# A change to a kernel

A Trainium2 kernel in raw Bass. Each change is traced through the code before it is run; then its result is given, and at the end why.

## The inputs

From the reference program:

~~~python
D_MODEL = 1024
BATCH = 1
SEQ = 1024
DEPTH = 1
MIX_WIDTH = D_MODEL
CONV_CH = MIX_WIDTH // 2
CONV_GROUPS = 8
CONV_WIDTH = 31
RWKV_HEAD = 64
RWKV_CH = MIX_WIDTH - CONV_CH
RWKV_HEADS = RWKV_CH // RWKV_HEAD
LORA_W = 32
LORA_A = 32
LORA_V = 32
LORA_G = 96
RWKV_IN = 3 * RWKV_CH + LORA_W + LORA_A + LORA_G
IN_COLS = 2 * CONV_CH + RWKV_IN
N_GROUPS = 4
EXPERTS_PER_GROUP = 8
N_EXPERTS = N_GROUPS * EXPERTS_PER_GROUP
TOP_K = 2
EXPERT_FF = 512
MOE_BLOCK = 512
PLE_DIM = 256
NORM_EPS = 1e-6
LN_EPS = 1e-5
GN_EPS = 64e-5
kernel_name = "hymba_conformer_rwkv7_hmoe"
~~~

The reference program's inputs, by name, type and shape:

~~~text
x: float32 [1, 1024, 1024]
p: float32 [1, 1, 1024, 256]
mix_norm: float32 [1, 1024]
w_in: float32 [1, 1024, 2720]
conv_w: float32 [1, 31, 512]
conv_b: float32 [1, 512]
conv_ln_g: float32 [1, 512]
conv_ln_b: float32 [1, 512]
rwkv_mu: float32 [1, 1696]
rwkv_w0: float32 [1, 512]
rwkv_w2: float32 [1, 32, 512]
rwkv_a0: float32 [1, 512]
rwkv_a2: float32 [1, 32, 512]
rwkv_g2: float32 [1, 96, 512]
rwkv_kk: float32 [1, 512]
rwkv_ka: float32 [1, 512]
rwkv_rk: float32 [1, 8, 64]
rwkv_gn_g: float32 [1, 512]
rwkv_gn_b: float32 [1, 512]
rwkv_v0: float32 [0, 512]
rwkv_v1: float32 [0, 512, 32]
rwkv_v2: float32 [0, 32, 512]
w_out: float32 [1, 1024, 1024]
ffn_norm: float32 [1, 1024]
router_group_w: float32 [1, 1024, 4]
router_group_b: float32 [1, 4]
router_expert_w: float32 [1, 4, 1024, 8]
router_expert_b: float32 [1, 4, 8]
expert_w_gate: float32 [1, 32, 1024, 512]
expert_w_up: float32 [1, 32, 1024, 512]
expert_w_down: float32 [1, 32, 512, 1024]
ple_norm: float32 [1, 1024]
ple_gate_w: float32 [1, 1024, 1024]
ple_proj_w: float32 [1, 256, 1024]
final_norm: float32 [1024]
~~~

## The kernel

This version passes the check below. Parts that the changes do not touch are left out, as marked.

~~~python
from contextlib import ExitStack
import numpy as np
import concourse.bass as bass
from concourse import mybir
F32 = mybir.dt.float32
BF16 = mybir.dt.bfloat16
I32 = mybir.dt.int32
U32 = mybir.dt.uint32
ALU = mybir.AluOpType
ACT = mybir.ActivationFunctionType
AX_X = mybir.AxisListType.X
P = 128
T = 1024
# ... lines 14 to 17 left out
PAIRS = 4
HD = 64
C = 64
NCH = T // C
TAPS = 31
G = 4
# ... lines 24 to 33 left out
LEVELS = (2, 4, 8, 16, 32)
# ... lines 35 to 58 left out
    both = lambda m: np.concatenate([m * (hj == 0), m * (hj == 1)], axis=1)
# ... lines 60 to 77 left out
class Chain:
    def __init__(self, eng, sem):
        self.eng, self.sem, self.base, self.n = eng, sem, 0, 0
    def link(self, ins):
        self.n += 1
        ins.then_inc(self.sem, 1)
        self.eng.wait_ge(self.sem, self.base + self.n)
    def enter(self, i, per):
        self.outer, self.per = self.base + self.n, per
        self.base, self.n = self.outer + i * per, 0
    def leave(self, count):
        assert self.n == self.per, (self.n, self.per)
        self.base, self.n = self.outer + count * self.per, 0
def program(nc, t):
    with ExitStack() as ctx:
        def sb(name, shape, dt=F32, where=ctx):
            return where.enter_context(nc.sbuf_tensor(name, shape, dt))
        def sem(name):
            return ctx.enter_context(nc.semaphore(name))
        ps = ctx.enter_context(nc.psum_tensor("ps", [P, 8, HALF], F32))
# ... lines 98 to 108 left out
        reset = sb("reset", [P, T], BF16)
# ... lines 110 to 113 left out
        PCH = sb("PCH", [P, NCH, PAIRS])
        def V(name, i=0, n=1, rows=P):
            return vec[0:rows, VCOL[name] + i:VCOL[name] + i + n]
        def VD(name, i):
            return vec[:, bass.ds(i + VCOL[name], 1)]
        def flat(x):
            return x[:, :, :].rearrange("p a c -> p (a c)")
        def flat2(x):
            return x.rearrange("p a b c -> p (a b c)")
        def twice(x):
            return x.unsqueeze(2).to_broadcast([P, PAIRS, 2, C])
        def over_pairs(m):
            return m.unsqueeze(1).to_broadcast([P, PAIRS, C])
        def over_pairs2(m):
            return m.rearrange("p (a c) -> p a c", a=2).unsqueeze(1).to_broadcast([P, PAIRS, 2, C])
        def K(name, n=None, rows=P):
            w = dict(_ccols)[name]
            return cst[0:rows, CCOL[name]:CCOL[name] + (n or w)]
        arena = sb("arena", [P, ARENA * 256])
        class Region:
            def __init__(self, kib):
                self.at = int(kib * 256)
            def take(self, *shape, rows=P):
                n = int(np.prod(shape))
                x = arena[0:rows, self.at:self.at + n]
                self.at += n
                assert self.at <= ARENA * 256
                if len(shape) == 1:
                    return x
                names = "abcde"[:len(shape)]
                return x.rearrange(f"p ({' '.join(names)}) -> p {' '.join(names)}",
                                   **{q: w for q, w in zip(names[1:], shape[1:])})
        m = Region(0)
        pk = m.take(NCH, PAIRS, 5, C)
        m = Region(80)
        uT = m.take(KT, T)
        wz = [m.take(KT * P) for s in range(3)]
        wa2 = m.take(P, rows=2 * 32)
        zr, zk, zv = (m.take(T + 1) for _ in range(3))
        zval = m.take(T)
        b_ld = m.take(T)
        b_e1 = m.take(T)
        b_c = m.take(T)
        b_a = m.take(T)
        b_rs = m.take(T)
        b_ks = m.take(T)
        b_t = m.take(T)
        b_kk = m.take(T)
        b_sq = m.take(T)
        lora_nrm = m.take(T)
        lora = lora_nrm[0:64, :]
        nrm = lora_nrm[64:66, :]
        wl = lora
        glu = m.take(TAPS - 1 + T)
# ... lines 168 to 187 stand in the diff
        squares = [hb[q] for q in (0, 1, 3, 4)]
        Ybd = m.take(NCH, 2, C)
        g2s = m.take(P, rows=96)
        bonesrk = m.take(P)
        gst = m.take(4, NCH)
        m = Region(0)
# ... lines 194 to 200 left out
        m = Region(160)
# ... lines 202 to 207 left out
        O1, O2, Os, slotm, rank, tbase = (m.take(TT, E) for _ in range(6))
        og, gl1, gl2 = (m.take(TT, G) for _ in range(3))
        esel, e2nd, o1, o2, ew = (m.take(TT, EPG) for _ in range(5))
        gmax, gtop, gsum, gp, m1, m2, etop, dm = (m.take(TT) for _ in range(8))
        cnt, nb, incl, excl = (m.take(E) for _ in range(4))
        ovc = m.take(OVF, E)
        ov = m.take(OVF + 1)
        m = Region(32)
# ... lines 216 to 221 left out
        m = Region(96)
# ... lines 223 to 227 left out
        m = Region(64)
        plew = m.take(KT, D)
        m = Region(96)
        projw = m.take(PLE // P, D)
        yg = [[m.take(D) for k in range(2)] for b in range(2)]
        hs, ns, ob, oq, th2 = ([m.take(D) for b in range(2)] for _ in range(5))
# ... lines 234 to 250 left out
        s_bdz = sem("s_bdz")
        s_bdx = [sem(f"s_bdx{b}") for b in range(2)]
        s_gram = [sem(f"s_gram{b}") for b in range(2)]
        s_turn = [sem(f"s_turn{b}") for b in range(2)]
# ... lines 255 to 260 stand in the diff
        s_ti = [sem(f"s_ti{b}") for b in range(2)]
        s_tt = [sem(f"s_tt{b}") for b in range(2)]
        s_scan = sem("s_scan")
        s_ru = sem("s_ru")
        s_s = sem("s_s"); s_y = sem("s_y")
        s_ti0 = [sem(f"s_ti0{b}") for b in range(2)]
        s_zero = sem("s_zero"); s_zf = sem("s_zf"); s_ycl = sem("s_ycl"); s_wout = sem("s_wout"); s_g2 = sem("s_g2")
# ... lines 268 to 285 left out
        NL = len(LEVELS)
        block = ctx.enter_context(nc.Block())
        @block.sync
        def _(sp):
# ... lines 290 to 299 left out
            with sp.Fori(1, TT // 2) as i:
# ... lines 301 to 306 left out
            with sp.Fori(0, PAIRS - 1) as j:
# ... lines 308 to 318 left out
                sp.dma_start(t["yconv"][j], yc[:, :]).then_inc(s_ycst, 16)
            for s in range(2):
                sp.wait_ge(s_zmm[s], 2 * PAIRS)
                sp.dma_start(wz[s][:, :], t["w_conv"][2 * (PAIRS - 1) + s]).then_inc(s_w[s], 16)
# ... lines 323 to 330 stand in the diff
            with sp.Fori(E, NBLK) as n:
                sp.dma_start(t["ybuf"][bass.ds(n * BLK, BLK), :], zero[:, :]).then_inc(s_zf, 16)
# ... lines 333 to 338 stand in the diff
                sp.wait_ge(s_gmm, p)
                sp.dma_start(g2s[:, :], t["g2"][p]).then_inc(s_g2, 16)
            sp.wait_ge(s_go, PAIRS)
            for b in range(2):
# ... lines 343 to 346 left out
            with sp.Fori(1, TT // 2) as i:
# ... lines 348 to 355 left out
            def block_rows(b, n):
                sp.dma_start(xb[b][:, :], t["xbuf"][bass.ds(n * BLK, BLK), :]).then_inc(s_xb[b], 16)
# ... lines 358 to 366 left out
            with sp.Fori(0, E // 2 - 1) as i:
# ... lines 368 to 376 left out
            with sp.Fori(0, OVF) as n:
                with sp.If(novf > n):
                    e = sp.value_load(ctl[0:1, bass.ds(n, 1)], min_val=0, max_val=E - 1)
# ... lines 380 to 382 left out
                    sp.dma_start(wg[0][:, :, :], t["wg"][bass.ds(e, 1)].rearrange("o (k p) f -> p (o k) f", p=P))\
                        .then_inc(s_wg[0], 16)
                    sp.dma_start(wu[0][:, :, :], t["wu"][bass.ds(e, 1)].rearrange("o (k p) f -> p (o k) f", p=P))\
                        .then_inc(s_wu[0], 16)
                    sp.wait_ge(s_dn, n + E)
                    sp.dma_start(wd[0][:, :, :], t["wd"][bass.ds(e, 1)].rearrange("o (k p) d -> p (o k) d", p=P))\
# ... lines 389 to 398 left out
            with sp.Fori(1, TT // 2) as i:
# ... lines 400 to 405 left out
        def _(pe):
            pe.sem_inc(s_zmm[2], 1)
            pe.wait_ge(s_const, 32)
            ident = K("ident")
            with pe.Fori(0, TT // 2) as i:
                for b in range(2):
                    pe.wait_ge(s_xn, 2 * i + b + 1)
                    pe.wait_ge(s_uT, 2 * i + b + 1)
                    for k in range(KT):
                        last = pe.transpose(ps[:, 2 * b + k // 4, (k % 4) * P:(k % 4 + 1) * P],
                                            xn[b][:, k * P:(k + 1) * P], ident)
# ... lines 417 to 430 left out
            with pe.Fori(0, PAIRS) as j:
# ... lines 432 to 448 left out
                for h in range(2):
                    last = pe.matmul(ps[64:66, 6 + h, :], K("sel2"), b_sq[:, h * HALF:(h + 1) * HALF],
# ... lines 451 to 459 left out
            pe.wait_ge(s_z[1], 2 * PAIRS + 1)
            pe.wait_ge(s_z[0], 2 * PAIRS + 1)
            def bank(b, q, w):
                return ps[:, 3 * b + q, 0:PAIRS * w].rearrange("p (a w) -> p a w", a=PAIRS)
# ... lines 464 to 503 stand in the diff
                        pe.wait_ge(s_ti[b], NL * i + lv + 1)
# ... lines 505 to 548 stand in the diff
            for h2 in range(2):
                for j in range(PAIRS):
                    last = pe.matmul(ps[:, 6 + h2, :], K("ones"), yconv[:, j, h2 * HALF:(h2 + 1) * HALF],
                                     start=(j == 0), stop=(j == PAIRS - 1))
            last.then_inc(s_lnm, 1)
            pe.wait_ge(s_lnc, PAIRS)
            for h2 in range(2):
                for j in range(PAIRS):
                    pe.wait_ge(s_lnsq, j + 1)
                    last = pe.matmul(ps[:, 6 + h2, :], K("ones"), squares[j][:, h2 * HALF:(h2 + 1) * HALF],
                                     start=(j == 0), stop=(j == PAIRS - 1))
            last.then_inc(s_lnq, 1)
            with pe.Fori(0, PAIRS) as p:
# ... lines 562 to 573 left out
                for n in range(NCH):
                    last = pe.matmul(ps[:, n // 8, (n % 8) * C:(n % 8 + 1) * C],
                                     Ybd[:, n, :, :].rearrange("p a c -> p (a c)"), K("istack"), start=True, stop=True)
# ... lines 577 to 581 left out
            with pe.Fori(0, TT // 2) as i:
# ... lines 583 to 591 left out
                for b in range(2):
# ... lines 593 to 595 left out
                    for k in range(KT):
                        last = pe.transpose(ps[:, 4 + k // 4, (k % 4) * P:(k % 4 + 1) * P], u2s[b][:, k * P:(k + 1) * P],
                                            ident)
# ... lines 599 to 605 left out
            pe.matmul(ps[:, 0, 0:TT * E], K("before"), flat(Os), start=True, stop=True)
            pe.matmul(ps[:, 1, 0:TT * E], K("ones"), flat(Os), start=True, stop=True).then_inc(s_cmm, 1)
            def turn_rows(n, b, q):
                pe.wait_ge(s_xb[b], 16 * q + 16)
                pe.wait_ge(s_xts, n + 1)
                for k in range(KT):
                    last = pe.transpose(ps[:, 4 + k // 4, (k % 4) * P:(k % 4 + 1) * P], xb[b][:, k * P:(k + 1) * P], ident)
# ... lines 613 to 664 left out
            def gate_tile(n, b, i):
# ... lines 666 to 672 left out
                for k in range(2):
                    last = pe.transpose(ps[:, 0, k * P:(k + 1) * P], pin[b][:, k * P:(k + 1) * P], ident)
# ... lines 675 to 687 left out
            with pe.Fori(0, TT // 2) as i:
# ... lines 689 to 691 left out
        def _(act):
            act.sem_inc(s_z[2], 1)
            act.sem_inc(s_y, 2)
# ... lines 695 to 697 left out
            with act.Fori(0, TT // 2) as i:
                mine.enter(i, 2)
                for b in range(2):
                    act.wait_ge(s_x[b], 16 * i + 16)
                    col = bass.ds(2 * i + b, 1)
                    mine.link(act.activation(b_e1[:, :], xin[b][:, 0:D], ACT.Square, accum_out=ssq[:, col]))
                    act.activation(std[:, col], ssq[:, col], ACT.Sqrt, scale=1.0 / D, bias=eps_rms[:, :]).then_inc(s_std, 1)
            mine.leave(TT // 2)
            def evac(s, n, out, func, rows=P, **kw):
                act.wait_ge(s_zmm[s], n + 1)
                act.activation(out, ps[0:rows, 2 * s:2 * s + 2, :].rearrange("p a c -> p (a c)"), func,
                               **kw).then_inc(s_z[s], 1)
            evac(0, 0, zr[0:64, 1:T + 1], ACT.Copy, 64)
            evac(1, 0, zk[0:96, 1:T + 1], ACT.Copy, 96)
# ... lines 712 to 716 left out
            with act.Fori(0, PAIRS) as j:
                act.wait_ge(s_dmm, j + 1)
                act.wait_ge(s_pair, j + 1)
                act.activation(b_ld[:, :], low, ACT.Tanh, scale=0.5, bias=w0h[:, bass.ds(j, 1)]).then_inc(s_dth, 1)
                evac(0, 2 * j + 1, zr[:, 1:T + 1], ACT.Copy)
                act.wait_ge(s_amm, j + 1)
                act.activation(b_a[:, :], low, ACT.Tanh, scale=0.5, bias=a0h[:, bass.ds(j, 1)]).then_inc(s_ath, 1)
                evac(1, 2 * j + 1, zk[:, 1:T + 1], ACT.Copy)
                evac(2, j + 1, zv[:, 1:T + 1], ACT.Copy)
# ... lines 726 to 731 left out
                act.activation(b_sq[:, :], b_kk[:, :], ACT.Square).then_inc(s_sq, 1)
                evac(0, 2 * j + 2, zval[:, :], ACT.Copy)
                act.wait_ge(s_ssmm, j + 1)
                act.activation(nrm[:, :], ps[64:66, 6:8, :].rearrange("p a c -> p (a c)"), ACT.Sqrt).then_inc(s_nrm, 1)
# ... lines 736 to 766 stand in the diff
            act.wait_ge(s_lnq, 1)
            act.activation(hb[2][:, :], low, ACT.Sqrt, scale=1.0 / 512, bias=eps_ln[:, :]).then_inc(s_lns, 1)
            lin, tnh = (hb[3], hb[0]), (hb[4], hb[1])
            for j in range(PAIRS):
# ... lines 771 to 773 left out
                act.activation(lin[j % 2][:, :], yconv[:, j, :], ACT.Identity, scale=lngh[:, j:j + 1],
# ... lines 775 to 777 left out
            with act.Fori(0, PAIRS) as p:
# ... lines 779 to 781 left out
                act.activation(gst[:, 2, :], gst[:, 1, :], ACT.Sqrt, scale=1.0 / HD, bias=eps_gn[:, :]).then_inc(s_gsd, 1)
# ... lines 783 to 785 left out
            with act.Fori(0, TT // 2) as i:
                mine.enter(i, 2)
                for b in range(2):
                    n = 2 * i + b
                    act.wait_ge(s_omm, n + 1)
                    tok = bass.ds(256 * i + P * b, P)
                    act.activation(yTs[b][:, 0:PAIRS, :], yconv[:, :, tok], ACT.Copy)
                    act.activation(yTs[b][:, PAIRS:KT, :], yT[:, :, tok], ACT.Copy).then_inc(s_yts, 1)
                for b in range(2):
                    n = 2 * i + b
                    act.wait_ge(s_h, n + 3)
                    mine.link(act.activation(osq[:, :], h[:, bass.ds(n, 1), :].rearrange("p o d -> p (o d)"), ACT.Square,
                                             accum_out=ssq2[:, bass.ds(n, 1)]))
                    act.activation(std2[:, bass.ds(n, 1)], ssq2[:, bass.ds(n, 1)], ACT.Sqrt, scale=1.0 / D,
                                   bias=eps_rms[:, :]).then_inc(s_sd2, 1)
                for b in range(2):
                    act.wait_ge(s_t2, 2 * i + b + 1)
                    act.activation(flat(u2T), ps[:, 4:6, :].rearrange("p a c -> p (a c)"), ACT.Copy).then_inc(s_u2T, 1)
            mine.leave(TT // 2)
            act.wait_ge(s_rte, 1)
            act.activation(flat(gl2), flat(gl2), ACT.Exp).then_inc(s_rta, 1)
# ... lines 807 to 813 left out
            def rows_turned(n):
                act.wait_ge(s_xtm, n + 1)
                act.activation(flat(xTs), ps[:, 4:6, :].rearrange("p a c -> p (a c)"), ACT.Copy).then_inc(s_xts, 1)
# ... lines 817 to 819 left out
            def hidden_turned(n):
                act.wait_ge(s_htm, n + 1)
                act.activation(flat(hTs), ps[:, 6, :], ACT.Copy).then_inc(s_hts, 1)
            def rows_out(n, b, q):
                act.wait_ge(s_dn, n + 1)
                act.wait_ge(s_yst[b], 16 * q + 16)
                act.activation(ys[b][:, :], ps[:, 2:4, :].rearrange("p a c -> p (a c)"), ACT.Copy).then_inc(s_ye, 1)
                act.wait_ge(s_ye, n + 2)
                act.dma_start(t["ybuf"][bass.ds(n * BLK, BLK), :], ys[b][:, :]).then_inc(s_yst[b], 16)
            rows_turned(0)
            hidden_tanh(0)
            with act.Fori(0, E // 2 - 1) as i:
# ... lines 832 to 844 left out
            with act.Fori(0, OVF) as m2:
# ... lines 846 to 858 left out
            def moe_norm(n, b):
                col = bass.ds(n, 1)
# ... lines 861 to 863 left out
            def embedding_turned(n):
                act.wait_ge(s_ptm, n + 1)
                act.activation(flat(pT), ps[:, 0, 0:PLE], ACT.Copy).then_inc(s_pT, 1)
            def gate_and_out(n, b):
                col = bass.ds(n, 1)
# ... lines 869 to 877 left out
            with act.Fori(0, TT // 2 - 1) as i:
                mine.enter(i, 4)
# ... lines 880 to 883 left out
            mine.leave(TT // 2 - 1)
# ... lines 885 to 890 left out
        def _(pool):
            pool.memset(glu[:, 0:TAPS - 1], 0.0).then_inc(s_pool, 1)
            pool.memset(reset[:, :], 1.0).then_inc(s_pool, 1)
            pool.wait_ge(s_pool, 2)
# ... lines 895 to 913 stand in the diff
                            pool.wait_ge(s_xmm[b], NL * i + lv - 1)
# ... lines 915 to 921 stand in the diff
                    pool.wait_ge(s_u2, 2 * i + b + 1)
                    pool.tensor_copy(u2[:, bass.ds(2 * i + b, 1), :].rearrange("p o d -> p (o d)"), u2s[b][:, :])\
                        .then_inc(s_u2c, 1)
            pool.wait_ge(s_slot, 2)
# ... lines 926 to 942 left out
        def _(dve):
# ... lines 944 to 955 left out
            with dve.Fori(0, TT // 2) as i:
                own.enter(i, 2)
                for b in range(2):
                    col = bass.ds(2 * i + b, 1)
# ... lines 960 to 962 left out
                for b in range(2):
                    dve.wait_ge(s_xT, 2 * i + b + 1)
                    for q in range(2):
                        gain = V("mixg", 4 * q, 4).unsqueeze(2).to_broadcast([P, 4, P])
                        last = dve.tensor_tensor(uT[:, 4 * q:4 * q + 4, bass.ds(256 * i + P * b, P)],
                                                 ps[:, 2 * b + q, :].rearrange("p (k c) -> p k c", k=4), gain, ALU.mult)
                    last.then_inc(s_uT, 1)
            own.leave(TT // 2)
# ... lines 971 to 973 left out
            def shift(z, out, mu, rows=P):
                own.link(dve.tensor_tensor(out, z[0:rows, 0:T], z[0:rows, 1:T + 1], ALU.subtract))
                return dve.scalar_tensor_tensor(out=out, in0=out, scalar=mu, in1=z[0:rows, 1:T + 1],
                                                op0=ALU.mult, op1=ALU.add)
            dve.wait_ge(s_z[0], 1)
            shift(zr, lora[:, :], V("mu_wa", rows=64), 64).then_inc(s_lora, 1)
            dve.wait_ge(s_z[1], 1)
            shift(zk, sg_lo[:, :], V("mu_g", rows=96), 96).then_inc(s_glo, 1)
# ... lines 982 to 984 left out
            def chunked(x):
                return x.rearrange("p (n c) -> p n c", c=C)
            with dve.Fori(0, PAIRS) as j:
                own.enter(j, 43)
                def packed(kind):
                    return pk[:, :, bass.ds(j, 1), kind, :].rearrange("p n o c -> p n (o c)")
# ... lines 991 to 1003 left out
                own.link(dve.tensor_tensor(b_t[:, :], zv[:, 0:T], zv[:, 1:T + 1], ALU.subtract))
                own.link(dve.scalar_tensor_tensor(out=packed(4), in0=chunked(b_t[:, :]), scalar=VD("mu_v", j),
                                                  in1=chunked(zv[:, 1:T + 1]), op0=ALU.mult, op1=ALU.add))
# ... lines 1007 to 1012 left out
                dve.tensor_copy(PCH[:, :, bass.ds(j, 1)], chunked(b_e1[:, :])[:, :, C - 1:C])
# ... lines 1014 to 1026 left out
                own.link(dve.scalar_tensor_tensor(out=glu[:, TAPS - 1:TAPS - 1 + T], in0=b_sq[:, :], scalar=1.0,
                                                  in1=zval[:, :], op0=ALU.add, op1=ALU.mult))
                dve.wait_ge(s_ycst, 16 * j + 16)
                def tap(s):
                    return convwh[:, bass.ds(j * TAPS + s, 1)]
                own.link(dve.tensor_scalar(yc[:, :], glu[:, 0:T], tap(0), VD("convb", j), ALU.mult, ALU.add))
                for s in range(1, TAPS):
                    ins = dve.scalar_tensor_tensor(out=yc[:, :], in0=glu[:, s:s + T], scalar=tap(s), in1=yc[:, :],
                                                   op0=ALU.mult, op1=ALU.add)
                    if s < TAPS - 1:
                        own.link(ins)
                ins.then_inc(s_yc, 1)
            own.leave(PAIRS)
# ... lines 1040 to 1082 stand in the diff
            own.link(dve.memset(Ybd[:, :, :, :], 0.0))
            low = ps[:, 6:8, :].rearrange("p a c -> p (a c)")
            dve.wait_ge(s_lnm, 1)
            for j in range(PAIRS):
                dve.scalar_tensor_tensor(out=yconv[:, j, :], in0=low, scalar=-1.0 / 512, in1=yconv[:, j, :],
# ... lines 1088 to 1092 left out
            for j in range(PAIRS):
                dve.tensor_tensor(yconv[:, j, :], yconv[:, j, :], hb[2][:, :], ALU.mult).then_inc(s_lnn, 1)
            lin, tnh = (hb[3], hb[0]), (hb[4], hb[1])
            for j in range(PAIRS):
                dve.wait_ge(s_lnt, 2 * j + 2)
                dve.scalar_tensor_tensor(out=yconv[:, j, :], in0=tnh[j % 2][:, :], scalar=1.0, in1=lin[j % 2][:, :],
# ... lines 1099 to 1102 left out
            with dve.Fori(0, PAIRS) as p:
                own.enter(p, 6)
                yv = Yall[:, :, bass.ds(p, 1), :].rearrange("p n o c -> p n (o c)")
                one = lambda kind: pk[:, :, bass.ds(p, 1), kind, :].rearrange("p n o c -> p n (o c)")
                wide = lambda x: x.unsqueeze(2).to_broadcast([x.shape[0], NCH, HD])
                own.link(dve.tensor_reduce(gst[:, 0, :], yv, AX_X, ALU.add))
                own.link(dve.tensor_scalar(gst[:, 0, :], gst[:, 0, :], -1.0 / HD, None, ALU.mult))
                dve.tensor_tensor(chunked(Yc[:, :]), yv, wide(gst[:, 0, :]), ALU.add).then_inc(s_gc, 1)
                dve.tensor_scalar(bonesrk[:, :], K("bones"), VD("rk", p), None, ALU.mult)
# ... lines 1112 to 1117 left out
                for h2 in range(2):
                    rows = slice(64 * h2, 64 * h2 + 64)
                    last = dve.tensor_tensor(Ybd[rows, :, h2, :], chunked(Yc[rows, :]), wide(gst[rows, 3, :]), ALU.mult)
# ... lines 1121 to 1127 left out
                dve.tensor_tensor(yT[:, bass.ds(p, 1), :].rearrange("p o d -> p (o d)"), b1[:, :], banks(4), ALU.mult)\
                    .then_inc(s_go, 1)
            own.leave(PAIRS)
# ... lines 1131 to 1133 left out
            with dve.Fori(0, TT // 2) as i:
                own.enter(i, 2)
                for b in range(2):
# ... lines 1137 to 1139 left out
                    dve.tensor_tensor(h[:, bass.ds(n, 1), :].rearrange("p o d -> p (o d)"), banks(2 * b), xo[b][:, :],
                                      ALU.add).then_inc(s_h, 1)
                for b in range(2):
                    n = 2 * i + b
                    dve.wait_ge(s_sd2, n + 1)
                    own.link(dve.reciprocal(rstd2[:, bass.ds(n, 1)], std2[:, bass.ds(n, 1)]))
# ... lines 1146 to 1169 left out
            four = lambda x: x.rearrange("p t (g e) -> p t g e", g=G)
# ... lines 1171 to 1181 left out
            dve.tensor_tensor(flat(Os), flat(O1), flat(O2), ALU.add).then_inc(s_rte, 1)
# ... lines 1183 to 1289 left out
def kernel(**inputs):
# ... lines 1291 to 1332 left out
    t["yconv"] = nc.dram_tensor("dr_yconv", (PAIRS, P, T), F32, kind="Internal").ap()
# ... lines 1334 to 1338 left out
~~~

## The check

Each version is built for the chip and then run in the instruction-level simulator with its race detector on. The run must end, and the outputs must be finite and agree with the reference within bounds. A version can fail by a data race, a semaphore race, a deadlock, NaN or inf, wrong values, a read of memory that it has not written, or a refusal by the build. The simulator fills memory that was never written with NaN and refuses most reads of bytes that still belong to an earlier tile.

## Change 1, to the kernel above

~~~diff
--- before.py
+++ after.py
@@ -168,20 +168,24 @@
         yc = m.take(T)
         xin = [zr, zk]
         xn = [zv, zval]
+        Yall = pk[:, :, :, 0, :]
         m = Region(80)
-        Yall = m.take(NCH, PAIRS, HD)
-        yconv = m.take(PAIRS, T)
-        bdx = [m.take(PAIRS * 5, 2, C) for b in range(2)]
-        ktb = [[m.take(PAIRS, P) for b in range(2)] for q in range(2)]
-        vtk = [m.take(PAIRS, HD) for b in range(2)]
-        aak, arb, ark = ([m.take(PAIRS, 2, C) for b in range(2)] for _ in range(3))
+        four = lambda *shape: [[m.take(*shape) for b in range(2)] for u in range(2)]
+        bdar = four(PAIRS * 2, 2, C)
+        bdbkv = [m.take(PAIRS * 3, 2, C) for b in range(2)]
+        btk, ktk = four(PAIRS, P), four(PAIRS, P)
+        vtk = four(PAIRS, HD)
+        aak, arb, ark = four(PAIRS, 2, C), four(PAIRS, 2, C), four(PAIRS, 2, C)
+        TiT2 = four(PAIRS, 2, C)
         LT = [m.take(PAIRS, C) for b in range(2)]
         Loff = [[m.take(PAIRS, 2, C) for q in range(2)] for b in range(2)]
-        Ti2, TiT2, X2 = ([m.take(PAIRS, 2, C) for b in range(2)] for _ in range(3))
+        Ti, Xc = ([m.take(PAIRS, C) for b in range(2)] for _ in range(2))
+        X2 = [m.take(PAIRS, 2, C) for b in range(2)]
         R, U, S0, S1, Stmp = (m.take(PAIRS, HD) for _ in range(5))
         S = [S0, S1]
         zero = m.take(D)
-        m = Region(112)
+        m = Region(96)
+        yconv = m.take(PAIRS, T)
         yT = m.take(PAIRS, T)
         wout = m.take(KT, D)
         hb = [m.take(T) for _ in range(5)]
@@ -255,6 +259,7 @@
         s_msk = [sem(f"s_msk{b}") for b in range(2)]
         s_tok = [sem(f"s_tok{b}") for b in range(2)]
         s_loff = [sem(f"s_loff{b}") for b in range(2)]
+        s_xc = [sem(f"s_xc{b}") for b in range(2)]
         s_xmm = [sem(f"s_xmm{b}") for b in range(2)]
         s_x2 = [sem(f"s_x2{b}") for b in range(2)]
         s_tmm = [sem(f"s_tmm{b}") for b in range(2)]
@@ -323,8 +328,6 @@
             sp.wait_ge(s_yc, PAIRS)
             sp.dma_start(t["yconv"][PAIRS - 1], yc[:, :]).then_inc(s_ycst, 16)
             sp.wait_ge(s_ycst, 16 * (PAIRS + 1))
-            for j in range(PAIRS):
-                sp.dma_start(yconv[:, j, :], t["yconv"][j]).then_inc(s_ycl, 16)
             sp.wait_ge(s_zero, 1)
             with sp.Fori(0, NBLK) as n:
                 sp.dma_start(t["xbuf"][bass.ds(n * BLK, BLK), :], zero[:, :]).then_inc(s_zf, 16)
@@ -333,6 +336,8 @@
             sp.wait_ge(s_zf, 16 * ZEROS)
             sp.wait_ge(s_y, NCH + 2)
             sp.wait_ge(s_s, NCH + 1)
+            for j in range(PAIRS):
+                sp.dma_start(yconv[:, j, :], t["yconv"][j]).then_inc(s_ycl, 16)
             sp.dma_start(g2s[:, :], t["g2"][0]).then_inc(s_g2, 16)
             sp.dma_start(wout[:, :, :], t["w_out"].rearrange("(k p) d -> p k d", p=P)).then_inc(s_wout, 16)
             with sp.Fori(1, PAIRS) as p:
@@ -464,40 +469,67 @@
             scan6 = ps[:, 6, 0:PAIRS * HD].rearrange("p (a w) -> p a w", a=PAIRS)
             scan6u = ps[:, 6, 256:512].rearrange("p (a w) -> p a w", a=PAIRS)
             scan7 = ps[:, 7, 0:PAIRS * HD].rearrange("p (a w) -> p a w", a=PAIRS)
-            def bd(b, p, kind):
-                return bdx[b][:, 5 * p + kind, :, :].rearrange("p a c -> p (a c)")
             def two(x, p):
                 return x[:, p, :, :].rearrange("p a c -> p (a c)")
-            pe.wait_ge(s_s, 1)
-            with pe.Fori(0, NCH // 2) as i:
-                for b in range(2):
-                    c = 2 * i + b
-                    ar = [pk[:, bass.ds(c, 1), p, 0:2, :].rearrange("p o a c -> p (o a c)") for p in range(PAIRS)]
+            def scan_r(i, u, b):
+                c = 2 * i + b
+                pe.wait_ge(s_tt[b], NL * i + NL)
+                pe.wait_ge(s_y, c + 2)
+                pe.wait_ge(s_s, c + 1)
+                for p in range(PAIRS):
+                    pe.matmul(scan6[:, p, :], two(bdar[u][b], 2 * p), S[b][:, p, :], start=True, stop=False)
+                    last = pe.matmul(scan6[:, p, :], two(aak[u][b], p), vtk[u][b][:, p, :], start=False, stop=True)
+                last.then_inc(s_scan, 1)
+            def scan_u(i, u, b):
+                pe.wait_ge(s_ru, 4 * i + 2 * b + 1)
+                for p in range(PAIRS):
+                    last = pe.matmul(scan6u[:, p, :], two(TiT2[u][b], p), R[:, p, :], start=True, stop=True)
+                last.then_inc(s_scan, 1)
+            def scan_sy(i, u, b):
+                pe.wait_ge(s_ru, 4 * i + 2 * b + 2)
+                for p in range(PAIRS):
+                    pe.matmul(scan7[:, p, :], btk[u][b][:, p, :], U[:, p, :], start=True, stop=False)
+                    last = pe.matmul(scan7[:, p, :], ktk[u][b][:, p, :], vtk[u][b][:, p, :], start=False, stop=True)
+                last.then_inc(s_scan, 1)
+                for p in range(PAIRS):
+                    pe.matmul(scan6[:, p, :], two(bdar[u][b], 2 * p + 1), S[b][:, p, :], start=True, stop=False)
+                    pe.matmul(scan6[:, p, :], two(arb[u][b], p), U[:, p, :], start=False, stop=False)
+                    last = pe.matmul(scan6[:, p, :], two(ark[u][b], p), vtk[u][b][:, p, :], start=False, stop=True)
+                last.then_inc(s_scan, 1)
+            def prepare(i, u, scan):
+                def step(f, b):
+                    if scan:
+                        f(i - 1, 1 - u, b)
+                for b in range(2):
+                    ar = [pk[:, bass.ds(2 * i + b, 1), p, 0:2, :].rearrange("p o a c -> p (o a c)") for p in range(PAIRS)]
                     pe.wait_ge(s_bdx[b], i + 1)
                     for p in range(PAIRS):
-                        last = pe.matmul(bank(b, 0, P)[:, p, :], bd(b, p, 2), ar[p], start=True, stop=True)
+                        last = pe.matmul(bank(b, 0, P)[:, p, :], two(bdbkv[b], 3 * p), ar[p], start=True, stop=True)
                     last.then_inc(s_gram[b], 1)
                     for p in range(PAIRS):
-                        last = pe.matmul(bank(b, 1, P)[:, p, :], bd(b, p, 3), ar[p], start=True, stop=True)
+                        last = pe.matmul(bank(b, 1, P)[:, p, :], two(bdbkv[b], 3 * p + 1), ar[p], start=True, stop=True)
                     last.then_inc(s_gram[b], 1)
                     for p in range(PAIRS):
-                        last = pe.transpose(bank(b, 2, P)[:, p, :], bd(b, p, 2), ident)
+                        last = pe.transpose(bank(b, 2, P)[:, p, :], two(bdbkv[b], 3 * p), ident)
                     last.then_inc(s_turn[b], 1)
+                step(scan_r, 0)
                 for b in range(2):
                     pe.wait_ge(s_msk[b], 3 * i + 2)
                     for p in range(PAIRS):
-                        last = pe.transpose(bank(b, 0, P)[:, p, :], bd(b, p, 3), ident)
+                        last = pe.transpose(bank(b, 0, P)[:, p, :], two(bdbkv[b], 3 * p + 1), ident)
                     last.then_inc(s_turn[b], 1)
                     pe.wait_ge(s_msk[b], 3 * i + 3)
                     for p in range(PAIRS):
-                        last = pe.matmul(bank(b, 1, HD)[:, p, :], bd(b, p, 4), K("istack"), start=True, stop=True)
+                        last = pe.matmul(bank(b, 1, HD)[:, p, :], two(bdbkv[b], 3 * p + 2), K("istack"),
+                                         start=True, stop=True)
                     last.then_inc(s_turn[b], 1)
                 for b in range(2):
                     pe.wait_ge(s_tok[b], 3 * i + 1)
                     pe.wait_ge(s_ti0[b], i + 1)
                     for p in range(PAIRS):
-                        last = pe.transpose(bank(b, 2, P)[:, p, :], two(TiT2[b], p), ident)
+                        last = pe.matmul(bank(b, 2, C)[:, p, :], two(TiT2[u][b], p), K("istack"), start=True, stop=True)
                     last.then_inc(s_tmm[b], 1)
+                step(scan_u, 0)
                 for lv in range(NL):
                     for b in range(2):
                         pe.wait_ge(s_loff[b], NL * i + lv + 1)
@@ -505,44 +537,36 @@
                         if lv == 0:
                             pe.wait_ge(s_tok[b], 3 * i + 3)
                         for p in range(PAIRS):
-                            last = pe.matmul(bank(b, 0, P)[:, p, :], two(Loff[b][lv % 2], p), two(Ti2[b], p),
+                            last = pe.matmul(bank(b, 0, C)[:, p, :], two(Loff[b][lv % 2], p), Ti[b][:, p, :],
                                              start=True, stop=True)
                         last.then_inc(s_xmm[b], 1)
+                    if lv < 3:
+                        step((scan_sy, scan_r, scan_sy)[lv], (0, 1, 1)[lv])
                     for b in range(2):
                         if lv > 0:
                             pe.wait_ge(s_tt[b], NL * i + lv)
-                        pe.wait_ge(s_x2[b], NL * i + lv + 1)
                         if lv < NL - 1:
+                            pe.wait_ge(s_xc[b], NL * i + lv + 1)
                             for p in range(PAIRS):
-                                last = pe.matmul(bank(b, 1, P)[:, p, :], two(TiT2[b], p), two(X2[b], p),
+                                last = pe.matmul(bank(b, 1, C)[:, p, :], two(TiT2[u][b], p), Xc[b][:, p, :],
                                                  start=True, stop=True)
                             last.then_inc(s_tmm[b], 1)
+                        pe.wait_ge(s_x2[b], NL * i + lv + 1)
                         for p in range(PAIRS):
-                            last = pe.matmul(bank(b, 2, P)[:, p, :], two(X2[b], p), two(TiT2[b], p),
+                            last = pe.matmul(bank(b, 2, P)[:, p, :], two(X2[b], p), two(TiT2[u][b], p),
                                              start=True, stop=True)
                         last.then_inc(s_tmm[b], 1)
-                for b in range(2):
-                    pe.wait_ge(s_tt[b], NL * i + NL)
-                    pe.wait_ge(s_y, 2 * i + b + 2)
-                    pe.wait_ge(s_s, 2 * i + b + 1)
-                    for p in range(PAIRS):
-                        pe.matmul(scan6[:, p, :], bd(b, p, 0), S[b][:, p, :], start=True, stop=False)
-                        last = pe.matmul(scan6[:, p, :], two(aak[b], p), vtk[b][:, p, :], start=False, stop=True)
-                    last.then_inc(s_scan, 1)
-                    pe.wait_ge(s_ru, 4 * i + 2 * b + 1)
-                    for p in range(PAIRS):
-                        last = pe.matmul(scan6u[:, p, :], two(TiT2[b], p), R[:, p, :], start=True, stop=True)
-                    last.then_inc(s_scan, 1)
-                    pe.wait_ge(s_ru, 4 * i + 2 * b + 2)
-                    for p in range(PAIRS):
-                        pe.matmul(scan7[:, p, :], ktb[0][b][:, p, :], U[:, p, :], start=True, stop=False)
-                        last = pe.matmul(scan7[:, p, :], ktb[1][b][:, p, :], vtk[b][:, p, :], start=False, stop=True)
-                    last.then_inc(s_scan, 1)
-                    for p in range(PAIRS):
-                        pe.matmul(scan6[:, p, :], bd(b, p, 1), S[b][:, p, :], start=True, stop=False)
-                        pe.matmul(scan6[:, p, :], two(arb[b], p), U[:, p, :], start=False, stop=False)
-                        last = pe.matmul(scan6[:, p, :], two(ark[b], p), vtk[b][:, p, :], start=False, stop=True)
-                    last.then_inc(s_scan, 1)
+                    if lv == 1:
+                        step(scan_u, 1)
+            pe.wait_ge(s_s, 1)
+            prepare(0, 0, False)
+            with pe.Fori(0, NCH // 4 - 1) as i:
+                prepare(2 * i + 1, 1, True)
+                prepare(2 * i + 2, 0, True)
+            prepare(NCH // 2 - 1, 1, True)
+            for b in range(2):
+                for f in (scan_r, scan_u, scan_sy):
+                    f(NCH // 2 - 1, 1, b)
             pe.wait_ge(s_y, NCH + 2)
             pe.wait_ge(s_s, NCH + 1)
             pe.wait_ge(s_ycl, 16 * PAIRS)
@@ -736,31 +760,52 @@
                 evac(1, 2 * j + 2, b_sq[:, :], ACT.Tanh, scale=0.5)
             def bank(b, q, w):
                 return ps[:, 3 * b + q, 0:PAIRS * w]
-            act.wait_ge(s_bdz, 2)
-            with act.Fori(0, NCH // 2) as i:
-                for b in range(2):
-                    act.wait_ge(s_y, 2 * i + b + 1)
+            def block_diagonal(i, u):
+                for b in range(2):
                     for hd in range(2):
                         rows = slice(64 * hd, 64 * hd + 64)
-                        src = pk[rows, bass.ds(2 * i + b, 1), :, :, :].rearrange("p o a k c -> p (o a k) c")
-                        last = act.activation(bdx[b][rows, :, hd, :], src, ACT.Copy)
+                        for out, kinds in ((bdar[u][b], slice(0, 2)), (bdbkv[b], slice(2, 5))):
+                            src = pk[rows, bass.ds(2 * i + b, 1), :, kinds, :].rearrange("p o a k c -> p (o a) k c")
+                            out = out.rearrange("p (a k) h c -> p a k h c", a=PAIRS)
+                            last = act.activation(out[rows, :, :, hd, :], src, ACT.Copy)
                     last.then_inc(s_bdx[b], 1)
+            def y_out(i, b):
+                act.wait_ge(s_scan, 8 * i + 4 * b + 4)
+                act.activation(Yall[:, bass.ds(2 * i + b, 1), :, :].rearrange("p o a c -> p (o a) c"),
+                               ps[:, 6, 0:PAIRS * HD].rearrange("p (a c) -> p a c", a=PAIRS), ACT.Copy).then_inc(s_y, 1)
+            def prepare(i, u, scan, more):
                 for b in range(2):
                     act.wait_ge(s_turn[b], 3 * i + 1)
-                    act.activation(flat(ktb[0][b]), bank(b, 2, P), ACT.Copy).then_inc(s_tok[b], 1)
+                    act.activation(flat(btk[u][b]), bank(b, 2, P), ACT.Copy).then_inc(s_tok[b], 1)
                 for b in range(2):
                     act.wait_ge(s_turn[b], 3 * i + 2)
-                    act.activation(flat(ktb[1][b]), bank(b, 0, P), ACT.Copy).then_inc(s_tok[b], 1)
+                    act.activation(flat(ktk[u][b]), bank(b, 0, P), ACT.Copy).then_inc(s_tok[b], 1)
                     act.wait_ge(s_turn[b], 3 * i + 3)
-                    act.activation(flat(vtk[b]), bank(b, 1, HD), ACT.Copy).then_inc(s_tok[b], 1)
+                    act.activation(flat(vtk[u][b]), bank(b, 1, HD), ACT.Copy).then_inc(s_tok[b], 1)
                 for lv in range(NL):
                     for b in range(2):
                         act.wait_ge(s_xmm[b], NL * i + lv + 1)
-                        act.activation(flat2(X2[b]), bank(b, 0, P), ACT.Copy).then_inc(s_x2[b], 1)
-                for b in range(2):
-                    act.wait_ge(s_scan, 8 * i + 4 * b + 4)
-                    act.activation(Yall[:, bass.ds(2 * i + b, 1), :, :].rearrange("p o a c -> p (o a c)"),
-                                   ps[:, 6, 0:PAIRS * HD], ACT.Copy).then_inc(s_y, 1)
+                        if lv < NL - 1:
+                            act.activation(flat(Xc[b]), bank(b, 0, C), ACT.Copy).then_inc(s_xc[b], 1)
+                        for hd in range(2):
+                            rows = slice(64 * hd, 64 * hd + 64)
+                            last = act.activation(X2[b][rows, :, hd, :],
+                                                  ps[rows, 3 * b, 0:PAIRS * C].rearrange("p (a c) -> p a c", a=PAIRS),
+                                                  ACT.Copy)
+                        last.then_inc(s_x2[b], 1)
+                    if scan and lv in (1, 3):
+                        y_out(i - 1, (lv - 1) // 2)
+                    if more and lv == 3:
+                        block_diagonal(i + 1, 1 - u)
+            act.wait_ge(s_bdz, 8)
+            block_diagonal(0, 0)
+            prepare(0, 0, False, True)
+            with act.Fori(0, NCH // 4 - 1) as i:
+                prepare(2 * i + 1, 1, True, True)
+                prepare(2 * i + 2, 0, True, True)
+            prepare(NCH // 2 - 1, 1, True, False)
+            for b in range(2):
+                y_out(NCH // 2 - 1, b)
             for j in range(PAIRS):
                 act.wait_ge(s_lnc, j + 1)
                 act.activation(squares[j][:, :], yconv[:, j, :], ACT.Square).then_inc(s_lnsq, 1)
@@ -895,19 +940,18 @@
             pool.memset(reset[:, :].rearrange("p (n c) -> p n c", c=C)[:, :, 0:1], 0.0).then_inc(s_pool, 1)
             pool.wait_ge(s_pair, PAIRS + 1)
             pool.wait_ge(s_ycst, 16 * (PAIRS + 1))
-            for b in range(2):
-                pool.memset(bdx[b][:, :, :, :], 0.0).then_inc(s_bdz, 1)
+            for x in bdar[0] + bdar[1] + bdbkv + X2:
+                pool.memset(x, 0.0).then_inc(s_bdz, 1)
             pool.memset(zero[:, :], 0.0).then_inc(s_zero, 1)
             pool.memset(S[0][:, :, :], 0.0).then_inc(s_s, 1)
-            pool.wait_ge(s_bdz, 2)
+            pool.wait_ge(s_bdz, 8)
             own = Chain(pool, s_pool)
             own.n = 3
-            with pool.Fori(0, NCH // 2) as i:
-                own.enter(i, 2)
+            def prepare(i, u):
                 for b in range(2):
                     pool.wait_ge(s_msk[b], 3 * i + 1)
-                    own.link(pool.tensor_tensor(TiT2[b], twice(LT[b][:, :, :]), over_pairs2(K("first2")), ALU.mult))
-                    pool.tensor_tensor(TiT2[b], TiT2[b], over_pairs2(K("ident")), ALU.add).then_inc(s_ti0[b], 1)
+                    own.link(pool.tensor_tensor(TiT2[u][b], twice(LT[b][:, :, :]), over_pairs2(K("first2")), ALU.mult))
+                    pool.tensor_tensor(TiT2[u][b], TiT2[u][b], over_pairs2(K("ident")), ALU.add).then_inc(s_ti0[b], 1)
                 for lv in range(NL):
                     for b in range(2):
                         if lv >= 2:
@@ -915,7 +959,11 @@
                         mask = cst[:, CCOL["levels2"] + lv * P:CCOL["levels2"] + (lv + 1) * P]
                         pool.tensor_tensor(Loff[b][lv % 2][:, :, :, :], twice(LT[b][:, :, :]), over_pairs2(mask),
                                            ALU.mult).then_inc(s_loff[b], 1)
-            own.leave(NCH // 2)
+            with pool.Fori(0, NCH // 4) as i:
+                own.enter(i, 4)
+                prepare(2 * i, 0)
+                prepare(2 * i + 1, 1)
+            own.leave(NCH // 4)
             pool.sem_inc(s_u2c, 2)
             with pool.Fori(0, TT // 2) as i:
                 for b in range(2):
@@ -1040,43 +1088,61 @@
             dve.wait_ge(s_ycst, 16 * (PAIRS + 1))
             def bank(b, q, w):
                 return ps[:, 3 * b + q, 0:PAIRS * w].rearrange("p (a w) -> p a w", a=PAIRS)
-            with dve.Fori(0, NCH // 2) as i:
-                own.enter(i, 2)
+            def scan_r(i, b):
+                dve.wait_ge(s_scan, 8 * i + 4 * b + 1)
+                dve.tensor_copy(flat(R), ps[:, 6, 0:256]).then_inc(s_ru, 1)
+            def scan_u(i, b):
+                dve.wait_ge(s_scan, 8 * i + 4 * b + 2)
+                dve.tensor_copy(flat(U), ps[:, 6, 256:512]).then_inc(s_ru, 1)
+            def scan_s(i, b):
+                dve.wait_ge(s_scan, 8 * i + 4 * b + 3)
+                own.link(dve.tensor_tensor(flat(Stmp), ps[:, 7, 0:256], flat(S[b]), ALU.add))
+                decay = PCH[:, bass.ds(2 * i + b, 1), :].rearrange("p o a -> p (o a)").unsqueeze(2)\
+                    .to_broadcast([P, PAIRS, HD])
+                dve.tensor_tensor(S[1 - b][:, :, :], Stmp[:, :, :], decay, ALU.mult).then_inc(s_s, 1)
+            def prepare(i, u, scan):
+                def step(f, b):
+                    if scan:
+                        f(i - 1, b)
                 for b in range(2):
                     dve.wait_ge(s_gram[b], 2 * i + 1)
                     g1, g2 = bank(b, 0, P), bank(b, 1, P)
                     dve.tensor_tensor(LT[b][:, :, :], g1[:, :, 0:C], over_pairs(K("strict")), ALU.mult)\
                         .then_inc(s_msk[b], 1)
-                    dve.tensor_tensor(arb[b][:, :, :, :], twice(g1[:, :, C:P]), over_pairs2(K("incl2")), ALU.mult)\
+                    dve.tensor_tensor(arb[u][b], twice(g1[:, :, C:P]), over_pairs2(K("incl2")), ALU.mult)\
                         .then_inc(s_msk[b], 1)
                     dve.wait_ge(s_gram[b], 2 * i + 2)
-                    dve.tensor_tensor(aak[b][:, :, :, :], twice(g2[:, :, 0:C]), over_pairs2(K("strict2")), ALU.mult)
-                    dve.tensor_tensor(ark[b][:, :, :, :], twice(g2[:, :, C:P]), over_pairs2(K("incl2")), ALU.mult)\
+                    dve.tensor_tensor(aak[u][b], twice(g2[:, :, 0:C]), over_pairs2(K("strict2")), ALU.mult)
+                    dve.tensor_tensor(ark[u][b], twice(g2[:, :, C:P]), over_pairs2(K("incl2")), ALU.mult)\
                         .then_inc(s_msk[b], 1)
+                step(scan_r, 0)
                 for b in range(2):
                     dve.wait_ge(s_tmm[b], 2 * NL * i + 1)
-                    dve.tensor_copy(flat2(Ti2[b]), ps[:, 3 * b + 2, :]).then_inc(s_ti[b], 1)
+                    dve.tensor_copy(Ti[b][:, :, :], bank(b, 2, C)).then_inc(s_ti[b], 1)
+                step(scan_u, 0)
                 for lv in range(NL):
+                    if lv == 2:
+                        step(scan_u, 1)
                     for b in range(2):
                         if lv < NL - 1:
                             dve.wait_ge(s_tmm[b], 2 * NL * i + 2 * lv + 2)
-                            dve.tensor_tensor(flat2(Ti2[b]), flat2(Ti2[b]), ps[:, 3 * b + 1, :], ALU.add)\
+                            dve.tensor_tensor(Ti[b][:, :, :], Ti[b][:, :, :], bank(b, 1, C), ALU.add)\
                                 .then_inc(s_ti[b], 1)
                         dve.wait_ge(s_tmm[b], 2 * NL * i + min(2 * lv + 3, 2 * NL))
-                        dve.tensor_tensor(flat2(TiT2[b]), flat2(TiT2[b]), ps[:, 3 * b + 2, :], ALU.add)\
+                        dve.tensor_tensor(flat2(TiT2[u][b]), flat2(TiT2[u][b]), ps[:, 3 * b + 2, :], ALU.add)\
                             .then_inc(s_tt[b], 1)
-                for b in range(2):
-                    c = 2 * i + b
-                    dve.wait_ge(s_scan, 4 * c + 1)
-                    dve.tensor_copy(flat(R), ps[:, 6, 0:256]).then_inc(s_ru, 1)
-                    dve.wait_ge(s_scan, 4 * c + 2)
-                    dve.tensor_copy(flat(U), ps[:, 6, 256:512]).then_inc(s_ru, 1)
-                    dve.wait_ge(s_scan, 4 * c + 3)
-                    own.link(dve.tensor_tensor(flat(Stmp), ps[:, 7, 0:256], flat(S[b]), ALU.add))
-                    decay = PCH[:, bass.ds(c, 1), :].rearrange("p o a -> p (o a)").unsqueeze(2)\
-                        .to_broadcast([P, PAIRS, HD])
-                    dve.tensor_tensor(S[1 - b][:, :, :], Stmp[:, :, :], decay, ALU.mult).then_inc(s_s, 1)
-            own.leave(NCH // 2)
+                    if lv < 3:
+                        step((scan_s, scan_r, scan_s)[lv], (0, 1, 1)[lv])
+            prepare(0, 0, False)
+            with dve.Fori(0, NCH // 4 - 1) as i:
+                own.enter(i, 4)
+                prepare(2 * i + 1, 1, True)
+                prepare(2 * i + 2, 0, True)
+            own.leave(NCH // 4 - 1)
+            prepare(NCH // 2 - 1, 1, True)
+            for b in range(2):
+                for f in (scan_r, scan_u, scan_s):
+                    f(NCH // 2 - 1, b)
             dve.wait_ge(s_y, NCH + 2)
             dve.wait_ge(s_s, NCH + 1)
             dve.wait_ge(s_zf, 16 * ZEROS)
~~~

### Trace

**Step 1. The hunks in order.**
- Arena: `Yall` becomes a view of kind 0 of `pk`. Block-diagonal operands split into `bdar[u][b]` and `bdbkv[b]`. Most operands gain a second set `u`. `Ti`, `Xc` are compact. `yconv` moves to `Region(96)`.
- Semaphores: `s_xc[b]` is new.
- SP: the `yconv` loads move behind the `s_y` and `s_s` waits.
- PE: `prepare(i, u, scan)` interleaves the scan of pair `i - 1` with the preparation of pair `i`. Banks 0-5 serve preparation, 6-7 the scan.
- ACT: `block_diagonal`, `y_out`, `prepare`; `X2` is written in two row halves, `Xc` only for some levels.
- Pool: eight `s_bdz` memsets; unrolled by two with `own.enter(i, 4)`.
- DVE: compact `Ti`, with scan copies interleaved.

**Step 2. Space.** From 80 KiB: `bdar` 16 (to 96), `bdbkv` 12 (108), `btk` 8 (116), `ktk` 8 (124), `vtk` 4 (128), `aak`/`arb`/`ark` 24 (152), `TiT2` 8 (160), `LT` 2, `Loff` 8 (170), `Ti`/`Xc` 4 (174), `X2` 4 (178), five state tiles (183), `zero` 4 (187). The second layout at 96 has `yconv` to 112, `yT` to 128, `wout` to 160, `hb` to 180, `Ybd` to 188, and then `g2s`, `bonesrk` and `gst` to 189.25 KiB. Those last ends equal the old ones, because `yconv` was at 96 before. The arena already held 189.25 KiB, so 187 fits.

**Step 3. Does `yconv` overwrite live operands?** It overlaps `bdbkv` and part of `btk`. The load now follows `sp.wait_ge(s_y, NCH + 2)` and `sp.wait_ge(s_s, NCH + 1)`. `s_y` starts at 2 and gets 16 from `y_out`, the last one after the last `s_scan`. The PE completes matmuls in program order, so those reads are over.

**Step 4. Can `Yall` inside `pk` destroy inputs?** `y_out(i-1, b)` writes kind 0 of chunk `2(i-1)+b`. Its readers are the gram matmuls and `block_diagonal` for that chunk, both upstream of the `s_scan` value it waits for. The expressions that use other kinds in the normalisation are partly left out. The write touches kind 0 only, and which kinds those lines read is not shown.

**Step 5. Initialisation.** `bdar[0] + bdar[1] + bdbkv + X2` is 2+2+2+2 = 8 memsets, matching `act.wait_ge(s_bdz, 8)` and Pool's wait. The off-diagonal halves of `X2` are therefore zero before the PE reads them.

**Step 6. Compact algebra.** `TiT2.T @ istack` gives each head's 64 by 64 block stacked on 128 rows, with output `[P, 64]` per pair in 256 columns. `Loff.T @ Ti` and `TiT2.T @ Xc` keep that form. The shapes agree with `bank(b, q, C)`.

**Step 7. Reuse of `bdar` and `bdbkv`.** `block_diagonal(i + 1, 1 - u)` runs at `lv == 3`, after `y_out(i - 1, 1)` waited for `s_scan` 8(i-1)+8 = 8i. Those counts cover every read of `bdar[1-u]`. The earlier wait for `s_turn` 3i+3 covers `bdbkv`.

**Step 8. Chain counts.** DVE has one link in each `scan_s`, two per `prepare`, so four per trip, as `own.enter(i, 4)` says. Pool has two links per `prepare`, again four. Both assertions hold.

**Step 9. Counters for a preparation.**
- `s_tmm[b]`: 1 + 4×2 + 1 = 10 = 2·NL.
- `s_ti[b]`: 1 + 4 = 5 = NL.
- `s_tt[b]`, `s_x2[b]`, `s_xmm[b]`, `s_loff[b]`: 5 each.
- `s_xc[b]`: incremented under `if lv < NL - 1:`, so 4, not 5.

**Step 10. Does the PE's wait on `s_xc` use the same stride?** It is `pe.wait_ge(s_xc[b], NL * i + lv + 1)`. For i=0, lv=0..3 it asks 1, 2, 3, 4, and ACT gives exactly those. For i=1, lv=0 it asks 6. ACT ended i=0 at 4 and its i=1, lv=0 copy brings 5.

**Step 11. Can ACT get to the sixth increment?** In `prepare(1, 1, True)` the PE has issued the level-0 `s_xmm[b]` increments, bringing each to 6, and `scan_sy(0, 0, 0)`. It then stops at `s_xc[0] >= 6`. ACT, after `s_xc = 5` and `s_x2 = 6` at level 0, moves to level 1 and waits for `s_xmm[0] >= 7`. Only the PE's level-1 group supplies that, behind the blocked wait. The semaphore is new and its only printed increment is this one; the unchanged omitted lines predate the name. The cycle closes: the PE waits on ACT and ACT on the PE. It holds for every timing. A middle trip i=3 would want 16 with 13 available, and the last, i=7, 36 with 29, so the gap only grows.

**Step 12. Other cross-pair bank reuse.** At i=0, lv=4 the PE writes `bank(b, 2, P)` and DVE adds it into `TiT2`, incrementing `s_tt[b]` to 5. Next, `prepare(1, ...)` transposes into `bank(b, 2, P)` after only `s_bdx[b] >= 2`, which ACT gave at level 3. The wait `s_tt[b] >= 5` stands in `scan_r`, after those transposes. The removed scan block used to supply it first. Nothing printed orders the DVE read before this PE write. The Trainium skill's PSUM page says two engines in one bank and quadrant must be kept apart by a semaphore. Eight gram matmuls for the same `b` lie between, so actual overlap depends on timing, but the edge is missing. Bank 0 is closed by `s_x2[b]` and bank 1 by `s_ti[b]` at level 4.

**Step 13. Scan order.** `scan_r(…, 1)` at level 1 needs `y_out(…, 0)`, which ACT issues after its level-1 copies. The PE issued the level-1 products before that step, so no further cycle arises here.

**Step 14. Weighing.** Two faults stand. The bank 2 reuse is an unordered pair slightly earlier in the PE's stream, and a detector working purely on ordering could name it first. The `s_xc` stride is an arithmetic impossibility in the second preparation and stops the kernel on every schedule. The forecast is a deadlock, with the bank 2 race as the main alternative.

Verdict before the run: it deadlocks (chance of passing: 2 in 100).

### Result

The version failed with a data race.

~~~text
PsumBankConflict: PSUM bank conflict (core 0): PE WRITE(ps) and the earlier DVE READ(ps) both use PSUM bank 2, partitions 0-31, and nothing orders them: the earlier instruction is DVE instruction #291 and engine PE is only synchronized with DVE instructions through #290.
Prior Instruction I-4332 : DVE TensorTensor wait:S[s_tmm0]>=10 out=[dt.float32@arena_set+38912:[[49152, 128], [1, 512]]] in=[dt.float32@arena_set+38912:[[49152, 128], [1, 512]], dt.float32@ps_set+1024:[[4096, 128], [1, 512]]] op=AluOpType.add  update:S[s_tt0]++1
Current Instruction I-867 :  PE Matmult out=[dt.float32@ps_set+1024:[[4096, 128], [1, 128]]] in=[dt.float32@cst_set:[[1853, 128], [1, 128]], dt.float32@arena_set+24576:[[49152, 128], [1, 128]]] start_tensor_calc=True stop_tensor_calc=True is_transpose=True tile_size=(128, 128) tile_position=(0, 0) 
~~~

## Trying a fix

Step 12 found it: DVE #291 adds bank 2 into `TiT2` at level 4 and raises `s_tt0`, while PE I-867, a `bdbkv` transpose, is ordered only through #290. An `s_tt[b]` wait must precede it. Step 11's `s_xc` stride also needs mending.

~~~diff
--- before.py
+++ after.py
@@ -510,4 +510,5 @@
                         last = pe.matmul(bank(b, 1, P)[:, p, :], two(bdbkv[b], 3 * p + 1), ar[p], start=True, stop=True)
                     last.then_inc(s_gram[b], 1)
+                    pe.wait_ge(s_tt[b], NL * i)
                     for p in range(PAIRS):
                         last = pe.transpose(bank(b, 2, P)[:, p, :], two(bdbkv[b], 3 * p), ident)
@@ -547,5 +548,5 @@
                             pe.wait_ge(s_tt[b], NL * i + lv)
                         if lv < NL - 1:
-                            pe.wait_ge(s_xc[b], NL * i + lv + 1)
+                            pe.wait_ge(s_xc[b], (NL - 1) * i + lv + 1)
                             for p in range(PAIRS):
                                 last = pe.matmul(bank(b, 1, C)[:, p, :], two(TiT2[u][b], p), Xc[b][:, p, :],
~~~

The added wait asks 0 for pair 0 and then the 5 increments of each earlier pair. DVE can give them, since all their products are already issued, so no cycle arises. The `s_xc` wait now asks 4 per pair, exactly what ACT supplies. Chain counts and space stay unchanged. The main remaining risk is in left-out lines: the kinds of `pk` read after `Yall` replaced kind 0, and early users of the moved tiles. Neither looks likely to fail. Chance of passing: 87 in 100.

The patched version passed the check.

The run confirms that with both hunks the kernel passes; neither was tested alone, and the patched version was not run on a chip. The `s_tt[b]` wait cures the race: it orders the DVE's last bank 2 read before the next pair's transposes. It gives up their overlap, which was the hazard. The wait stands in the PE's one stream, so the wait for `b` 0 also holds back the gram matmuls for `b` 1. Waits for both `b` at the end of `prepare` would also serve, but would hold back the next gram matmuls for `b` 0 too.

## Why change 1 failed

The Trainium skill's page "PSUM — Partial Sum Buffer" wants semaphores per bank and quadrant, since the chip does not arbitrate. Before the change, each trip's closing scan block waited for `NL * i + NL` on `s_tt[b]`. On a chip the results can be wrong when timing makes the two accesses overlap. For the second fault, a wait that stands for the same event in each pair needs a stride equal to the increments per pair, here `NL - 1`.

The trace in hindsight. Step 14 ranked the two faults wrongly. It chose the deadlock as the fault that "stops the kernel on every schedule", while step 12 had said of the race that "actual overlap depends on timing". The check does not need overlap. It looks for a missing order, and that is missing on every schedule. In pair 1 the transposes come before `step(scan_r, 0)` and before the level-0 wait on `s_xc`, so the race is met first.

The arithmetic of steps 9 to 11 recounts correctly. That deadlock follows from the code but was not seen in a run, since the check of change 1 stopped earlier and the patched version mends both places at once. Its wait, `(NL - 1) * i + lv + 1`, asks 5 at the point where the old one asked 6.

To carry over. When a software-pipelining change moves a block holding a wait, check whether that wait also guarded the next trip's first write to a PSUM bank or to any other reused buffer. Rank a missing cross-engine edge as certain for an ordering checker, and by its place in the instruction stream against any later hang.
